# A change to a kernel

A Trainium2 kernel in raw Bass. Each change is traced through the code before it is run; then its result is given, and at the end why.

## The inputs

From the reference program:

~~~python
D_MODEL = 1024
BATCH = 1
SEQ = 256
DEPTH = 2
GRID_W = 64
CTX_LEN = 256
NORM_EPS = 1e-6
ROPE_BASE = 10000.0
NEG_INF = -1e30
A_HEADS = 8
A_KV_HEADS = 2
A_HEAD_DIM = 64
WINDOW = 128
A_BLOCK = 128
B_WIDTH = 512
B_GROUPS = 4
B_CHUNK = 128
C_HEADS = 8
C_Q_LORA = 384
C_KV_LORA = 256
C_NOPE = 64
C_ROPE = 32
C_V = 64
C_BLOCK = 128
D_WIDTH = 512
D_CONV = 3
N_EXPERTS = 16
EXPERT_FF = 1024
EC_FACTOR = 2
A_Q_W = A_HEADS * A_HEAD_DIM
A_KV_W = A_KV_HEADS * A_HEAD_DIM
EVEN_CTX_COLS = 2 * A_KV_W
EVEN_IN = EVEN_CTX_COLS + A_Q_W + 2 * B_WIDTH
EVEN_OUT = A_Q_W + B_WIDTH
ODD_CTX_COLS = C_KV_LORA + C_ROPE
ODD_IN = ODD_CTX_COLS + C_Q_LORA + 3 * D_WIDTH
ODD_OUT = C_HEADS * C_V + D_WIDTH
N_EVEN = (DEPTH + 1) // 2
N_ODD = DEPTH // 2
HEAD_DIM = 64
DIL_GROUPS = ((128, 1), (512, 4), (2048, 16))
HEADS_PER_DIL_GROUP = 4
N_HEADS_A = HEADS_PER_DIL_GROUP * len(DIL_GROUPS)
N_HEADS_B = 6
N_HEADS_C = 6
N_HEADS = N_HEADS_A + N_HEADS_B + N_HEADS_C
ROPE_THETA = 500000.0
def setup_inputs(seed=0):
    out = dict(first_inputs(seed))
    for name, value in second_inputs(seed + 1).items():
        if name != "x":
            out[name + "_2"] = value
    return out
def setup_inputs(seed=0):
    import zlib
    import numpy as np
    out = dict(_drawn_inputs(seed))
    spreads = {}
    factors = {'mod_b': 3.142,
     'norm2_g': 2.799,
     'ev_sink': 8.0,
     'ev_sgu_norm_g': 4.486,
     'od_q_norm_g': 8.0,
     'od_kv_norm_g': 8.0}
    for name, (base, spread) in spreads.items():
        noise = np.random.default_rng([zlib.crc32(name.encode()), seed]).standard_normal(out[name].shape)
        drawn = base * np.exp(spread * noise) if base else spread * noise
        out[name] = jnp.asarray(drawn.astype(out[name].dtype))
    for name, factor in factors.items():
        out[name] = (out[name] * factor).astype(out[name].dtype)
    return out
~~~

## The kernel

This version passes the check below. Parts that the changes do not touch are left out, as marked.

~~~python
from contextlib import ExitStack
import itertools
import numpy as np
import concourse.bass as bass
from concourse import mybir
F32 = mybir.dt.float32
F32R = mybir.dt.float32r
ALU = mybir.AluOpType
ACT = mybir.ActivationFunctionType
AX = mybir.AxisListType
P = 128
D = 1024
SEQ = 256
TT = SEQ // P
KD = D // P
# ... lines 16 to 18 left out
SLOTS = 6
BANKS = 8
NCOL = CHUNK // KD
GRID_W = 64
N_EXP = 16
CAP = 2 * SEQ // N_EXP
PER_GROUP = P // CAP
GROUPS = N_EXP // PER_GROUP
# ... lines 27 to 32 left out
Q_LORA, KV_LORA, KR = 384, 256, 32
# ... lines 34 to 44 left out
N_FF = 8
def steps_of(n, stages):
    last = max(lag for _, lag in stages)
# ... lines 48 to 86 left out
OD_PAIRS = OD_HEADS // 2
# ... lines 88 to 119 left out
for at in (ATT_ACT, ATT_DVE):
# ... lines 121 to 138 left out
def odz_schedule():
    before = None
# ... lines 141 to 145 left out
        before = c
    yield "tail", None, None
    yield from (("z", before, t) for t in range(z_tiles("odz", before)))
# ... lines 149 to 163 left out
    return [(name, u, e, n) for e in range(2) for n in range(len(ab_banks(AB_UNITS[u])))]
def moe_schedule():
    yield "gather", 0, None
# ... lines 167 to 172 stand in the diff
                yield "gate", g, None
            yield "body", g, e
# ... lines 175 to 181 stand in the diff
TURNS_PER_LAYER = []
ALL_BANKS, GEMM_BANKS, ATT_BANKS, LAST_BANK, MID_BANKS = range(BANKS), range(0, 4), range(4, 8), range(7, 8), range(2, 6)
def _tickets():
    turns = [0] * BANKS
    at = {ALL_BANKS: 0, GEMM_BANKS: 0, ATT_BANKS: 0, LAST_BANK: 0, MID_BANKS: 0}
    def stage(name, keys, banks=ALL_BANKS):
        for k in (range(keys) if isinstance(keys, int) else keys):
            bank = banks[at[banks] % len(banks)]
            at[banks] += 1
            BANK_OF[name, k], TURN_OF[name, k] = bank, turns[bank]
            turns[bank] += 1
    def norm(name):
        stage(name, KD)
    for layer in range(2):
        streams = 2 if layer == 0 else 1
        L = str(layer)
# ... lines 198 to 252 left out
        if layer == 0:
            stage("modrow5", 4)
        stage("selT" + L, 1)
        stage("rank" + L, 1)
        for what, g, e in moe_schedule():
            if what == "gather":
# ... lines 259 to 269 stand in the diff
    at[ALL_BANKS] = 0
    norm("nmix")
    for c in QKV_ORDER:
        stage("qkv", [(c, t) for t in range(TT)], GEMM_BANKS)
    stage("merge", [(0, "gate", k, t) for k in range(3) for t in range(TT)], GEMM_BANKS)
    for piece in range(ATT_END):
        for which, name, u in ATT_EVENTS.get(piece, ()):
            stage(which, b2_tickets(which, name, u), ATT_BANKS)
    at[ALL_BANKS] = 4
    stage("merge", [(0, "branch", k, t) for k in range(3) for t in range(TT)])
    stage("merge", [(1, what, k, t) for what in ("gate", "branch") for k in range(3) for t in range(TT)])
# ... lines 281 to 284 left out
        stage(which, [(j, m) for m in range(4)] if which == "up" else [(j, t, h) for t in range(TT) for h in range(2)])
    TURNS_PER_LAYER[:] = [now - then for now, then in zip(turns, before)]
# ... lines 287 to 300 left out
def _chunks():
# ... lines 302 to 310 left out
    for n, key in enumerate(mods):
# ... lines 312 to 319 left out
    in_ring = [("moe0", k) for k in range(6 * N_EXP)] + [("odz", c) for c in ODZ_ORDER] + [("ukv", 0)]
    for key in in_ring + [("mix1", c) for c in range(2)] + [("moe1", k) for k in range(6 * N_EXP)]:
        put(key, None if key in EXTRA else next(ring.get(key[0], ring["odd"])))
    first = len(SLOT_OF)
    lap = [("qkv", c) for c in QKV_ORDER] + [("merge", c) for c in range(8)] + [("wo", c) for c in range(3)] + FF_ORDER
    assert len(lap) % SLOTS == len(lap) % len(B2_SLOTS) == 0
    CHUNK_LAP["b2"] = len(lap) // SLOTS
    for layer in range(B2_LAYERS):
        for n, key in enumerate(lap):
# ... lines 329 to 332 left out
B2_FIRST, N_CHUNKS = _chunks()
LOADS_OF = [SLOT_OF[:n + 1].count(s) for n, s in enumerate(SLOT_OF)]
QUARTERS = 4
LOADED_BY_QUARTERS, FREED_BY_QUARTERS = set(), set()
# ... lines 337 to 343 stand in the diff
def loads_of(n):
    return LOADS_OF[n]
def freed_for(n, quarter):
    before = [m for m in range(n) if SLOT_OF[m] == SLOT_OF[n]]
    if not before:
        return 0
    lent = (SLOT_OF[n] in SPARE_SLOTS) * ((n >= CHUNK_AT["moe0", 0]) + (n >= CHUNK_AT["moe1", 0]))
    still = QUARTERS - 1 - quarter if n in LOADED_BY_QUARTERS and before[-1] in FREED_BY_QUARTERS else 0
    return FREES_OF[before[-1]] + lent - still
def b2_chunk(name, k, layer):
    return CHUNK_AT[name, k] + layer * (CHUNK_LAP["b2"] * SLOTS)
# ... lines 355 to 373 left out
PIECES_PER_CHUNK = CHUNK // PIECE
# ... lines 375 to 378 left out
def fills_last(name, k, m):
    last = m == PIECES_PER_CHUNK - 1
# ... lines 381 to 394 left out
    before = None
# ... lines 396 to 408 left out
        before = (name, k)
# ... lines 410 to 415 left out
def _axial(rot):
    rows = SEQ // GRID_W
    row = np.repeat(np.arange(rows, dtype=np.float32), GRID_W)
# ... lines 419 to 424 left out
    return _rope(8, (np.arange(SEQ, dtype=np.float32)[:, None] * inv.astype(np.float32)[None, :]).astype(np.float32))
# ... lines 426 to 464 left out
EV_WEIGHTS = ((19456, 19968), (20480, 20992))
OD_WEIGHTS = ((7040, 19456), (6528, 22016))
SPARE_XN, SPARE_ZB, SPARE_CONV, SPARE_Q, SPARE_ODW, SPARE_JUNK, SPARE_RTMP = 0, 0, 3072, 3584, 5120, 6144, 6656
# ... lines 468 to 473 stand in the diff
B2_QT, B2_KT, B2_Q, B2_K = 0, 3072, 6144, 7168
B2_MASK, B2_ROPE, B2_RTMP = 19968, 21760, 21792
B2_BS, B2_BPT = 8192, 19456
# ... lines 477 to 482 left out
def program(nc, stream, base_c, small_c, ccols, x_in, modb, ev_pack, od_rope, od_pack, b2_masks, b2_rope, gains, out):
    with ExitStack() as ctx:
# ... lines 485 to 487 left out
        def sem(name):
            if name not in sems:
                sems[name] = ctx.enter_context(nc.semaphore(name))
            return sems[name]
        ring = sb("ring", [P, SLOTS, CHUNK])
# ... lines 493 to 503 left out
        slot_loaded = [sem(f"slot_loaded{s}") for s in range(SLOTS)]
        slot_free = [sem(f"slot_free{s}") for s in range(SLOTS)]
        filled_sem = [sem(f"filled{b}") for b in range(BANKS)]
        drained_sem = [sem(f"drained{b}") for b in range(BANKS)]
        def region(off, *shape):
            n = int(np.prod(shape))
            v = arena[:, off:off + n]
            if len(shape) == 2:
                return v.rearrange("p (a b) -> p a b", a=shape[0])
            if len(shape) == 3:
                return v.rearrange("p (a b c) -> p a b c", a=shape[0], b=shape[1])
            return v
        def parts(name, off, *shape):
# ... lines 517 to 524 left out
        def bank(name, key):
            return psum[BANK_OF[name, key]]
        def chunk(name, k):
            return ring[:, slot_of(CHUNK_AT[name, k]), :]
        def piece_of(name, k, m):
# ... lines 530 to 532 left out
            else:
                kts = 1 if name == "down" else 2
# ... lines 535 to 537 left out
        class Banks:
            def __init__(self, eng):
                self.eng, self.layer = eng, 0
            def turn(self, ticket, back=0):
                return TURN_OF[ticket] + (self.layer - back) * TURNS_PER_LAYER[BANK_OF[ticket]]
            def filled(self, name, key):
                self.eng.wait_ge(filled_sem[BANK_OF[name, key]], self.turn((name, key)) + 1)
            def drained(self, name, key, back=0):
                self.eng.wait_ge(drained_sem[BANK_OF[name, key]], self.turn((name, key), back) + 1)
            def vacant(self, name, key):
                if self.turn((name, key)):
                    self.eng.wait_ge(drained_sem[BANK_OF[name, key]], self.turn((name, key)))
        def frees(name, key):
            return drained_sem[BANK_OF[name, key]]
        def fills(name, key):
# ... lines 553 to 559 stand in the diff
            def add(self, ins):
                ins.then_inc(self.sem, 1)
                self.n += 1
            def sync(self):
                self.eng.wait_ge(self.sem, self.base + self.n)
# ... lines 565 to 570 left out
        bc = region(BC, 2, D)
        xn4 = region(XN, 4, D)
# ... lines 573 to 598 left out
        od_cat = region(OD_CAT, TT, D)
        moe_ht = [region(MOE_HT, KD, 512), region(MOE_HT, KD, SEQ)]
        moe_xn = region(MOE_XN, 4, D)
# ... lines 602 to 606 left out
        moe_gtst = region(MOE_GTST, 512)
        moe_xst = region(MOE_XST, 2 * KD * P)
        def moe_x(streams):
            n = KD * PER_GROUP * streams * CAP
            return moe_xst[:, 0:n].rearrange("p (k e s c) -> p k e s c", k=KD, e=PER_GROUP, s=streams)
        moe_sil = region(MOE_G, 2, 256)
# ... lines 613 to 618 stand in the diff
            v = spare_ring[:, off:off + int(np.prod(shape))]
            if len(shape) == 1:
                return v
# ... lines 622 to 626 left out
        od_xn = spare(SPARE_XN, 4, D)
# ... lines 628 to 691 left out
        def z_piece(name, c, k):
            w, rows = z_width(name, c), (k + OD_PAIRS) % KD if name == "mix1" else k
# ... lines 694 to 709 left out
        def _(sp):
# ... lines 711 to 728 left out
            rows = out.rearrange("a (t p) d -> p (a t) d", p=P)
            sp.wait_ge(sem("result0"), 1)
            sp.dma_start(rows[:, 0, :], b2_result[:, 0, :]).then_inc(sem("stored"), 16)
            sp.wait_ge(sem("result1"), 2)
            sp.dma_start(rows[:, 1, :], b2_result[:, 1, :]).then_inc(sem("stored"), 16)
            sp.wait_ge(sem("stored"), 32)
        @block.gpsimd
        def _(pool):
# ... lines 737 to 752 left out
            Banks(pool).drained("sgu", 3)
# ... lines 754 to 756 left out
            Banks(pool).drained("logit0", 0)
# ... lines 758 to 771 left out
            Banks(pool).drained("logit1", 0)
# ... lines 773 to 782 left out
        def _(pe):
# ... lines 784 to 786 left out
            def mm(o, lhsT, rhs, start, stop, sig=None):
                ins = pe.matmul(o, lhsT, rhs, start=start, stop=stop)
                if sig is not None:
                    ins.then_inc(sig, 1)
                elif owed:
                    ins.then_inc(slot_free[owed.pop(0)], 1)
# ... lines 793 to 818 left out
            def z_product(name, c, k):
# ... lines 820 to 835 left out
                for t in range(tiles):
                    width = z_width(name, c) if t < TT or name != "odz" else KV_LORA + KR
# ... lines 838 to 890 left out
            def mod_row(name, n, src, s):
                b.vacant(name, n)
                for qq in range(2):
                    at = 32 * (2 * (n % 2) + qq) + s
                    mm(bank(name, n)[:, qq * 256:(qq + 1) * 256], ident[:, at:at + 1].to_broadcast([P, P]), src, True, True,
                       fills(name, n) if qq == 1 else None)
# ... lines 897 to 900 left out
            def experts(layer):
                L = str(layer)
                streams = 2 - layer
                tiles = TT * streams
                rows = streams * CAP
                parts = P // rows
# ... lines 907 to 936 left out
                mm(o[:, 0:ne], tri_le, mkT[:, 0:ne], True, True)
                mm(o[:, ne:2 * ne], ones, mkT[:, 0:ne], True, False)
                mm(o[:, ne:2 * ne], tri_le, mkT[:, ne:2 * ne], False, True, fills("rank" + L, 0))
                width, yw = NCOL // parts, D // parts
                def gather(g):
                    pe.wait_ge(sem("hot" + L), (g + 1) * tiles)
                    for k in range(KD):
                        b.vacant("gather" + L, (g, k))
                        for s in range(streams):
                            for t in range(TT):
                                tok = s * TT + t
                                mm(bank("gather" + L, (g, k))[:, s * P:(s + 1) * P], moe_xn[:, tok, k * P:(k + 1) * P], moe_oh[:, tok, :],
                                   t == 0, t == TT - 1,
                                   fills("gather" + L, (g, k)) if (s, t) == (streams - 1, TT - 1) else None)
                def gate_turns(g):
                    pe.wait_ge(sem("gated" + L), (g + 1) * tiles)
                    b.vacant(moe, (g, "gate"))
                    for t in range(tiles):
                        turn(bank(moe, (g, "gate"))[:, t * P:(t + 1) * P], moe_gw[:, t, :],
# ... lines 956 to 970 stand in the diff
                        pe.wait_ge(sem(f"quarter{quarter}_of{n}"), 16)
                    elif quarter == 0 and (moe, at) in EXTRA:
                        x = EXTRA.index((moe, at))
# ... lines 974 to 979 left out
                def hidden(g, e, key, c):
                    at = (g * PER_GROUP + e) * 6 + c
                    xs = moe_x(streams)[:, :, e].rearrange("p k s c -> p k (s c)")
                    o = bank(moe, (g, e, key))
                    for k in range(KD):
# ... lines 985 to 990 left out
                        for q in range(parts):
                            last = k == KD - 1 and q == parts - 1
# ... lines 993 to 996 left out
                def turn_hidden(g, e, c):
                    b.drained(moe, (g, e, f"b{c}"))
                    b.vacant(moe, (g, e, f"t{c}"))
                    for j in range(width // P):
                        turn(bank(moe, (g, e, f"t{c}"))[:, j * P:(j + 1) * P], moe_g[:, c, j * P:(j + 1) * P],
                             sig=fills(moe, (g, e, f"t{c}")) if j == width // P - 1 else None)
                def down(g, e, c, kts):
                    at = (g * PER_GROUP + e) * 6 + 4 + c
                    o = bank(moe, (g, e, "y"))
                    for kt in kts:
# ... lines 1007 to 1010 left out
                        q, j = kt // (width // P), kt % (width // P)
                        lhs = moe_gtr[:, e % 2, c, j * P + q * rows:j * P + (q + 1) * rows]
                        for n in range(parts):
                            last = c == 1 and kt == 3 and n == parts - 1
                            mm(o[n * rows:(n + 1) * rows, 0:yw], lhs, moe_rows(moe, at, kt, 4)[:, n * yw:(n + 1) * yw],
                               c == 0 and kt == 0, c == 1 and kt == 3, fills(moe, (g, e, "y")) if last else None)
                        quarter_done(at, kt)
                for what, g, e in moe_schedule():
# ... lines 1019 to 1029 stand in the diff
                        hidden(g, e, "a0", 0)
                        hidden(g, e, "b0", 1)
                        hidden(g, e, "a1", 2)
                    elif what == "body":
                        turn_hidden(g, e, 0)
                        hidden(g, e, "b1", 3)
                    else:
                        down(g, e, 0, (0, 1))
                        turn_hidden(g, e, 1)
                        down(g, e, 0, (2, 3))
                        b.drained(moe, (g, e, "t1"))
                        down(g, e, 1, (0, 1, 2, 3))
# ... lines 1042 to 1079 left out
            def ev_out(u):
# ... lines 1081 to 1086 left out
                for n, kt in enumerate(ev_keys(u)):
                    for e in range(2):
                        cols = slice(64 * e, 64 * e + 64)
                        last = kt == 3
# ... lines 1091 to 1236 left out
            def od_out(u):
# ... lines 1238 to 1243 left out
                for n in range(4):
                    for e in range(2):
                        cols = slice(64 * e, 64 * e + 64)
                        mm(bank("odatt", ("o", u))[cols, 0:P], od_v[:, n, (2 * j + e) * 64:(2 * j + e + 1) * 64], od_pt[u % 2][:, e, n, :],
# ... lines 1248 to 1257 left out
            for i in range(B2_LAYERS):
                b.layer = i
                def x_turns(name, ks, ready):
                    for k in ks:
                        b.vacant(name, k)
                        for t in range(TT):
# ... lines 1264 to 1270 stand in the diff
                    x_turns("nmlp", ks, lambda k, t: b.drained("wo", (k // 3, t)))
                def split_piece(name, k, m, products):
                    p = PIECE_AT[name, k, m]
                    pe.wait_ge(sem("w_lo"), i * len(PIECES) + p + 1)
                    _, wh, wl = piece_of(name, k, m)
                    for n, (xh, xl, kt, cols, o, start, stop, ticket) in enumerate(products):
                        passes = [(xh, wh[:, kt, cols]), (xh, wl[:, kt, cols]), (xl, wh[:, kt, cols])]
                        for q, (x, w) in enumerate(passes):
# ... lines 1279 to 1283 left out
                            mm(o, x, w, start and q == 0, stop and q == 2, sig)
                    if m == PIECES_PER_CHUNK - 1:
                        used(name, k)
                def by_tokens(name, k, m, xh, xl, key, span, width):
                    out = []
                    for kt in (2 * m, 2 * m + 1):
                        for t in range(TT):
                            first, last = span(kt)
# ... lines 1292 to 1307 left out
                def columns_ready(pairs):
                    for pair in sorted(pairs):
                        for wh in range(2):
                            b.drained("qkT", (wh, pair // 4, pair % 4 // 2))
                def softmax_pair(kind, u):
# ... lines 1313 to 1315 left out
                    if kind == "s":
# ... lines 1317 to 1319 left out
                        for n, (first, end) in enumerate(ab_banks(unit)):
                            at = first
                            while at < end:
                                pair, t, kt = blocks[at]
# ... lines 1324 to 1340 left out
                    else:
# ... lines 1342 to 1347 left out
                        for r, (first, end) in enumerate(ab_rows(unit)):
                            key = (kind, u, r)
                            for m in range(first, end):
                                pair, _, kt = blocks[m]
# ... lines 1352 to 1355 left out
                def stick_pair(kind, j):
                    pair = 9 + j
# ... lines 1358 to 1388 left out
                for c in QKV_ORDER:
                    for t in range(TT):
                        b.vacant("qkv", (c, t))
                    for m in range(PIECES_PER_CHUNK):
                        if c == QKV_ORDER[0]:
                            for k in (2 * m, 2 * m + 1):
                                b.drained("nmix", k)
# ... lines 1396 to 1447 left out
                def down_ff(j):
# ... lines 1449 to 1452 left out
                    for m in range(PIECES_PER_CHUNK):
                        last = m == PIECES_PER_CHUNK - 1
# ... lines 1455 to 1458 left out
                def down_last(j):
# ... lines 1460 to 1467 left out
                    for n, (t, m, h) in enumerate(order):
                        if m not in [before[1] for before in order[:n]]:
                            pe.wait_ge(sem("w_lo"), i * len(PIECES) + PIECE_AT["down", j, m] + 1)
                        _, wh, wl = piece_of("down", j, m)
                        k, rows, cols = j % 2 * 4 + m, slice(t * P, (t + 1) * P), slice(h * 512, (h + 1) * 512)
# ... lines 1473 to 1485 left out
        def _(act):
            b = Banks(act)
            squares = [0]
            def copy(o, i, sig=None):
                ins = act.activation(o, i, ACT.Copy)
                if sig is not None:
                    ins.then_inc(sig, 1)
            def root(v, width, sig):
                act.activation(v, v, ACT.Sqrt, bias=eps, scale=1.0 / width).then_inc(sig, 1)
# ... lines 1495 to 1498 left out
            def square_sums(x, junk, tiles, ready, which=None):
# ... lines 1500 to 1502 left out
                for t in which or range(tiles):
# ... lines 1504 to 1507 left out
                    root(ss[:, t:t + 1], D, sem("root"))
# ... lines 1509 to 1516 left out
            def norm_split(half, pieces):
# ... lines 1518 to 1527 left out
                def high(k):
                    b.drained("n1_0", k)
                    copy(z_hi[:, k, :], z_tokens[:, k % 4, :], sem("z_tok_hi"))
# ... lines 1531 to 1538 left out
            def stream_split(name, s, tok, halves=range(2)):
                cols = slice(s * SEQ, (s + 1) * SEQ)
                for half in halves:
# ... lines 1542 to 1549 left out
                    for k in range(4 * half, 4 * half + 4):
                        b.drained(name, k // 2)
                        copy(z_hi[:, k, cols], z_tokens[:, k % 4, cols], sem("z_tok_hi"))
# ... lines 1553 to 1555 left out
            def z_split(name, c, k):
# ... lines 1557 to 1568 left out
                copy(high, src, sem("z_w_hi"))
            def mod_row(name, n):
                b.filled(name, n)
                dst = bc[:, n // 2, :].rearrange("p (c q j) -> p q c j", c=2, q=4)[:, 2 * (n % 2):2 * (n % 2) + 2]
                copy(dst, bank(name, n)[:, :].rearrange("p (q c j) -> p q c j", q=2, c=2), frees(name, n))
            def experts(layer):
                L = str(layer)
                moe = "moe" + L
                streams = 2 - layer
                tiles = TT * streams
                rows = streams * CAP
                parts = P // rows
                width = NCOL // parts
                b.drained("logitT" + L, 0)
                act.activation(lge[:, 0:tiles * N_EXP], lg[:, 0:tiles * N_EXP], ACT.Exp).then_inc(sem("lgt_exp"), 1)
                if layer == 0:
# ... lines 1585 to 1593 stand in the diff
                            b.filled(moe, (g, e, f"a{c}"))
                            act.activation(moe_sil[:, c, 0:width], bank(moe, (g, e, f"a{c}"))[:, 0:width], ACT.Silu)\
                                .then_inc(frees(moe, (g, e, f"a{c}")), 1)
                    elif what == "down":
                        for c in range(2):
                            b.filled(moe, (g, e, f"t{c}"))
                            copy(moe_gtr[:, e % 2, c, 0:width], bank(moe, (g, e, f"t{c}"))[:, 0:width], frees(moe, (g, e, f"t{c}")))
# ... lines 1601 to 1605 left out
            def ev_z_out(c):
                for t in range(4 if c < 2 else TT):
                    b.filled("evz", (c, t))
                    dst = (ev_u[:, t, :], ev_v[:, t, :], ev_vkq[:, t, 0:512], ev_vkq[:, t, 512:768])[c]
                    act.activation(dst, bank("evz", (c, t))[:, 0:z_width("evz", c)],
                                   ACT.Gelu_apprx_tanh if c < 2 else ACT.Copy).then_inc(frees("evz", (c, t)), 1)
# ... lines 1612 to 1629 left out
            def after_slot(p):
# ... lines 1631 to 1647 left out
                if p in CAT_HEADS:
# ... lines 1649 to 1651 left out
                    copy(z_hi[:, k, :], ev_ot[:, k, :], sem("cat_hi"))
                for k in CAT_TURNS.get(p, ()):
                    b.filled("cat0", k)
                    copy(z_hi[:, k, :], bank("cat0", k)[:, :], sem("cat_hi"))
                if p in GATE_ROWS:
                    act.wait_ge(sem("cat_lo"), EV_PAIRS)
                    mod_row("modrow0", GATE_ROWS[p])
# ... lines 1659 to 1662 left out
                    z_split(*Z_PIECES[p + EARLY_SPLIT])
                after_slot(p)
            square_sums(X, region(MIX_JUNK, 1, D), 4, lambda t: act.wait_ge(sem("x_mix"), 4 + t + 1))
# ... lines 1666 to 1674 stand in the diff
            n_sq = [0]
            def lora_squares(parts):
                for src, col in parts:
# ... lines 1678 to 1726 left out
            copy(od_kt[0][64:OD_DIM, :, :], bank("odkrT", 0)[64:OD_DIM, :].unsqueeze(1).to_broadcast([KR, 4, 512]), sem("od_kr_copied"))
# ... lines 1728 to 1734 left out
            for k in range(KD - OD_PAIRS):
                b.filled("cat1", k)
                copy(c1_hi[:, k, :], bank("cat1", k)[:, 0:SEQ], sem("cat_hi"))
            for kind, u, step in od_steps(OD_LAGS_ACT):
# ... lines 1739 to 1754 left out
                else:
                    b.filled("odatt", ("o", u))
                    copy(c1_hi[:, KD - OD_PAIRS + j, t * P:(t + 1) * P], bank("odatt", ("o", u))[:, 0:P], sem("od_out_hi"))
# ... lines 1758 to 1767 left out
            for i in range(B2_LAYERS):
# ... lines 1769 to 1774 left out
                def roots(at):
                    act.wait_ge(sem("b2_sq"), n_squares[0])
                    root(ss[:, at:at + TT], D, sem("b2_root"))
                def x_ready(t):
                    if i == 0:
                        x_done(act, 1, t)
                    else:
                        for h in range(2):
                            b.drained("down", (N_FF - 1, t, h), 1)
                def split_weights(name, k, m):
# ... lines 1785 to 1795 left out
                    copy(high, src, sem("w_hi"))
# ... lines 1797 to 1802 left out
                def attention(kind, name, u):
# ... lines 1804 to 1841 left out
                    else:
# ... lines 1843 to 1846 left out
                        copy(o_hi[:, half, :], b2_ocat[:, half, :], sem("ocat_hi"))
# ... lines 1848 to 1858 left out
                for what, name, k, m in split_order(ATT_CHUNKS + MLP_CHUNKS):
                    if what == "piece":
                        split_weights(name, k, m)
                        if (name, k, m) == ("qkv", QKV_ORDER[0], 3):
                            token_squares(X, region(B2_JUNK1, TT, D), 0, x_ready)
                            if i == 0:
                                act.wait_ge(sem("b2_xg"), TT)
                                token_squares(region(B2_XG, TT, D), region(B2_JUNK1, TT, D), TT, lambda t: act.wait_ge(sem("b2_sq"), t + 1))
                            roots(0)
                        elif (name, k, m) == ("qkv", QKV_ORDER[1], 1) and i == 0:
                            act.wait_ge(sem("b2_sums"), 1)
                            root(ss[:, TT:2 * TT], D, sem("b2_root"))
# ... lines 1871 to 1889 left out
                    elif what == "out" and name == "up":
                        for n in range(PIECES_PER_CHUNK):
# ... lines 1892 to 1894 left out
                            copy(b2_part[:, n, :], bank("up", (k, n))[:, SEQ:2 * SEQ], sem("b2_part"))
                    elif what == "late" and name == "up":
                        for n in range(2):
                            act.wait_ge(sem("b2_squared"), i * (2 * N_FF) + 2 * k + n + 1)
                            at = k % 2 * 4 + 2 * n
                            copy(o_hi[:, at:at + 2, :], b2_sq[:, n, :].rearrange("p (m q) -> p m q", m=2), sem("hidden_hi"))
# ... lines 1901 to 1905 left out
                    elif what == "late" and (name, k) == ("wo", 2):
                        token_squares(X, region(B2_JUNK2, TT, D), 0, lambda t: [b.drained("wo", (c, t)) for c in range(3)])
                        roots(0)
            junk, last = region(B2_JUNK2, TT, D), N_FF - 1
            n = squares[0]
            warm_up(warm[0])
            for h in range(2):
                b.drained("down", (last, 0, h))
            act.activation(junk[:, 0, :], X[:, 0, :], ACT.Square, accum_out=ss[:, 0:1]).then_inc(sem("sq"), 1)
            act.wait_ge(sem("sq"), n + 1)
            root(ss[:, 0:1], D, sem("root"))
            b.drained("down", (last, 1, 0))
            act.activation(junk[:, 1, 0:512], X[:, 1, 0:512], ACT.Square, accum_out=ss[:, 1:2]).then_inc(sem("sq"), 1)
            act.wait_ge(sem("sq"), n + 2)
            act.activation(ss[:, 1:2], ss[:, 1:2], ACT.Identity, bias=eps, scale=1.0 / D).then_inc(sem("sq"), 1)
            act.wait_ge(sem("gained"), 1)
            act.wait_ge(sem("last_rstd"), 1)
            act.activation(b2_result[:, 0, :], b2_result[:, 0, :], ACT.Copy, scale=rstd[:, 0:1]).then_inc(sem("result0"), 1)
            b.drained("down", (last, 1, 1))
            act.activation(junk[:, 1, 512:D], X[:, 1, 512:D], ACT.Square, accum_out=ss[:, 2:3]).then_inc(sem("sq"), 1)
            act.wait_ge(sem("sq"), n + 4)
            act.activation(ss[:, 2:3], ss[:, 2:3], ACT.Sqrt, bias=ss[:, 1:2], scale=1.0 / D).then_inc(sem("root"), 1)
            act.wait_ge(sem("gained"), 2)
            act.wait_ge(sem("last_rstd"), 2)
            act.activation(b2_result[:, 1, 0:512], b2_result[:, 1, 0:512], ACT.Copy, scale=rstd[:, 1:2]).then_inc(sem("result1"), 1)
        @block.vector
        def _(dve):
# ... lines 1933 to 2008 left out
            def add_gated(name, key, gate, x, tmp, width, sig=None):
                b.filled(name, key)
                dve.tensor_tensor(tmp[:, 0:width], bank(name, key)[:, 0:width], gate, ALU.mult).then_inc(frees(name, key), 1)
# ... lines 2012 to 2017 left out
            def mix_add(name, c, t):
                cols = slice(c * 512, (c + 1) * 512)
                tmp = mix_tmp[name == "mix1"]
                add_gated(name, (c, t), bc[:, t // TT, cols], X[:, t, cols], tmp[:, t % 2], 512, sem("x_mix"))
            def cat_low(layer, k, whole, width, sig):
                high, low = (c1_hi, c1_lo) if layer else (z_hi, z_lo)
                dve.wait_ge(sem("cat_hi"), KD * layer + k + 1)
                dve.tensor_tensor(low[:, k, 0:width], whole, high[:, k, 0:width].bitcast(F32), ALU.subtract).then_inc(sig, 1)
# ... lines 2026 to 2034 left out
            def combine_add(layer, g, n):
                name, t, c = f"comb{layer}", n // 2, n % 2
                x = X[:, t, c * 512:(c + 1) * 512]
                b.filled(name, (g, n))
                if g:
                    b.drained(name, (g - 1, n))
                dve.tensor_tensor(x, x, bank(name, (g, n))[:, :], ALU.add).then_inc(frees(name, (g, n)), 1)
            def experts(layer):
                L = str(layer)
                moe = "moe" + L
                streams = 2 - layer
                tiles = TT * streams
                rows = streams * CAP
                parts = P // rows
                width = NCOL // parts
# ... lines 2050 to 2080 left out
                yw = D // parts
                by_expert = lambda v: v.rearrange("p (e c) -> p e c", e=PER_GROUP)
                slots = iota.unsqueeze(1).to_broadcast([P, PER_GROUP, CAP])
                def one_hot(g):
                    for weigh in (False, True):
                        if weigh and g:
                            b.filled(moe, (g - 1, "gate"))
                        for tok in range(tiles):
# ... lines 2089 to 2094 left out
                            else:
                                dve.tensor_tensor(hot, spread(pos), slots, ALU.is_equal).then_inc(sem("hot" + L), 1)
                def gathered(g):
                    for k in range(KD):
                        b.filled("gather" + L, (g, k))
                        for s in range(streams):
                            ks = k * streams + s
                            ins = dve.tensor_scalar(moe_x(streams)[:, k, :, s, :], by_expert(bank("gather" + L, (g, k))[:, s * P:(s + 1) * P]),
                                                    scale[:, ks:ks + 1], shift[:, ks:ks + 1], ALU.mult, ALU.add)
                        ins.then_inc(frees("gather" + L, (g, k)), 1)
                def product(g, e, c):
                    b.filled(moe, (g, e, f"b{c}"))
                    b.drained(moe, (g, e, f"a{c}"))
                    dve.tensor_tensor(moe_g[:, c, 0:width], moe_sil[:, c, 0:width], bank(moe, (g, e, f"b{c}"))[:, 0:width], ALU.mult)\
                        .then_inc(frees(moe, (g, e, f"b{c}")), 1)
                def gated_out(g, e):
                    b.filled(moe, (g, e, "y"))
                    rows_of = slice(e * CAP, (e + 1) * CAP)
                    for s in range(streams):
                        for n in range(parts):
                            at, cols = n * rows + s * CAP, slice(n * yw, (n + 1) * yw)
# ... lines 2116 to 2121 stand in the diff
                one_hot(0)
# ... lines 2123 to 2138 stand in the diff
                            one_hot(g + 1)
                for t in range(TT):
                    x_done(dve, layer, t)
            scaled(X, xn4, 4, 4)
# ... lines 2143 to 2152 left out
            def ev_divide(u):
                cols, n = slice(2 * u, 2 * u + 2), len(ev_keys(u)) * P
# ... lines 2155 to 2300 left out
                    dve.wait_ge(sem("conv_done"), t + 1)
            for what, c, k in odz_schedule():
                if what == "w":
                    if not early_split("odz", c, k):
# ... lines 2305 to 2311 stand in the diff
                        stream_split("n1c", 1, 16, [CTX_SPLITS[k]])
                    if c == 3 and k in LORA_SCALES:
                        if k == LORA_SCALES[0]:
                            dve.wait_ge(sem("lora_root"), 2)
# ... lines 2316 to 2387 left out
            for i in range(B2_LAYERS):
# ... lines 2389 to 2396 left out
                def down_add(k, t, h):
                    b.filled("down", (k, t, h))
                    if k:
                        b.drained("down", (k - 1, t, h))
                    x = X[:, t, h * 512:(h + 1) * 512]
                    dve.scalar_tensor_tensor(out=x, in0=bank("down", (k, t, h))[:, :], scalar=mlp_scale[:, t:t + 1], in1=x,
                                             op0=ALU.mult, op1=ALU.add).then_inc(frees("down", (k, t, h)), 1)
                def final_gain():
                    dve.wait_ge(sem("fg_in"), 16)
                    for t in range(TT):
                        dve.tensor_tensor(region(B2_XG, TT, D)[:, t, :], X[:, t, :], final_g[0], ALU.mult).then_inc(sem("b2_xg"), 1)
# ... lines 2408 to 2515 left out
                def branch(c, n):
                    for t in range(TT):
                        gate, key = (c, "gate", n, t), (c, "branch", n, t)
                        b.filled("merge", key)
                        b.drained("merge", gate)
# ... lines 2521 to 2586 left out
            last, gain_row = N_FF - 1, final_g[1]
# ... lines 2588 to 2590 left out
            for h in range(2):
                b.drained("down", (last, 0, h))
# ... lines 2593 to 2596 left out
            b.drained("down", (last, 1, 0))
# ... lines 2598 to 2602 left out
            b.drained("down", (last, 1, 1))
# ... lines 2604 to 2608 left out
def _lay_out(a):
# ... lines 2610 to 2616 left out
    def columns(name, w, width=NCOL, first=0):
# ... lines 2618 to 2626 left out
    for layer in range(2):
        columns(f"mod{layer}", a["mod_w"][layer])
        at = CHUNK_AT[f"moe{layer}", 0]
# ... lines 2630 to 2642 left out
    per = CHUNK_LAP["b2"] * SLOTS
# ... lines 2644 to 2653 left out
        at = 0
# ... lines 2655 to 2662 left out
    rows = lambda v: np.broadcast_to(v.reshape(1, -1), (P, v.size))
# ... lines 2664 to 2692 left out
~~~

## The check

Each version is built for the chip and then run in the instruction-level simulator with its race detector on. The run must end, and the outputs must be finite and agree with the reference within bounds. A version can fail by a data race, a semaphore race, a deadlock, NaN or inf, wrong values, a read of memory that it has not written, or a refusal by the build. The simulator fills memory that was never written with NaN and refuses most reads of bytes that still belong to an earlier tile.

## Change 1, to the kernel above

~~~diff
--- before.py
+++ after.py
@@ -167,6 +167,8 @@
     for g in range(GROUPS):
         for e in range(PER_GROUP):
             yield "head", g, e
+            if (g, e) == (GROUPS - 1, PER_GROUP - 1):
+                yield "comb", g, None
             if e == 0:
                 if g:
                     yield "comb", g - 1, None
@@ -175,7 +177,7 @@
             if e == PER_GROUP - 1 and g < GROUPS - 1:
                 yield "gather", g + 1, None
             yield "down", g, e
-    yield "comb", GROUPS - 1, None
+    yield "last", GROUPS, None
 FF_ORDER = pipeline(N_FF, [("up", 0), ("down", 1)])
 BANK_OF = {}
 TURN_OF = {}
@@ -259,11 +261,12 @@
                 stage("gather" + L, [(g, k) for k in range(KD)])
             elif what == "gate":
                 stage("moe" + L, [(g, "gate")])
-            elif what == "comb":
-                if layer == 0 and g == GROUPS - 1:
-                    stage("modrow1", 4, ATT_BANKS)
+            elif what in ("comb", "last"):
+                if layer == 0 and what == "last":
                     at[ALL_BANKS] = 0
                 stage("comb" + L, [(g, m) for m in range(2 * TT * streams)])
+                if layer == 0 and what == "comb" and g == GROUPS - 1:
+                    stage("modrow1", 4)
             else:
                 stage("moe" + L, [(g, e, k) for k in (("a0", "b0", "a1") if what == "head" else ("t0", "b1") if what == "body" else ("y", "t1"))])
     before = list(turns)
@@ -337,7 +340,7 @@
 for L in range(2):
     in_order = [CHUNK_AT[f"moe{L}", k] for k in range(6 * N_EXP) if (f"moe{L}", k) not in EXTRA]
     FREED_BY_QUARTERS.update(in_order[:2])
-    LOADED_BY_QUARTERS.update(in_order[SLOTS:SLOTS + 2] + in_order[-1:])
+    LOADED_BY_QUARTERS.update(in_order[SLOTS:SLOTS + 2] + in_order[-2:])
 FREES_OF = [sum(QUARTERS if m in FREED_BY_QUARTERS else 1 for m in range(n + 1) if SLOT_OF[m] == s) for n, s in enumerate(SLOT_OF)]
 def slot_of(n):
     return SLOT_OF[n]
@@ -468,6 +471,7 @@
 MOE_XN, MOE_HT, MOE_YST, MOE_OH, MOE_AFF = 0, 4096, 4096, 8192, 22528
 MOE_GW, MOE_XST, MOE_G, MOE_GTR, MOE_GTST = 8704, 17408, 19456, 20480, 21504
 MOE_W = 22016
+MOE_LAST = (6144, 6400, 6912)
 MIX_TMP, MIX_JUNK = 7168, 8192
 OD_KT, OD_ZA, OD_ZC, OD_CQT, OD_CKVT, OD_KRS, OD_ROPE = (2048, 7808), 4096, 5440, 6016, 6784, 9856, 10880
 OD_QT, OD_S, OD_PT, OD_SHIFT, OD_CONVW, OD_RTMP, OD_CAT = 15360, 4096, (9856, 21504), 19968, 20480, 4096, 13312
@@ -553,7 +557,7 @@
             return filled_sem[BANK_OF[name, key]]
         def x_done(eng, layer, t):
             for c in range(2):
-                Banks(eng).drained(f"comb{layer}", (GROUPS - 1, 2 * t + c))
+                Banks(eng).drained(f"comb{layer}", (GROUPS, 2 * t + c))
         class Steps:
             def __init__(self, eng, semaphore):
                 self.eng, self.sem, self.base, self.n = eng, semaphore, 0, 0
@@ -613,6 +617,7 @@
         moe_g = region(MOE_G + 512, 2, 256)
         moe_gtr = region(MOE_GTR, 2, 2, 256)
         moe_yst = region(MOE_YST, 2, D)
+        last_gates, last_y, last_scale = (region(at, width) for at, width in zip(MOE_LAST, (SEQ, 512, 512)))
         mix_tmp = [region(at, 2, 512) for at in (MIX_TMP, MIX1_TMP)]
         spare_ring = ring[:, len(B2_SLOTS):SLOTS, :].rearrange("p a b -> p (a b)")
         def spare(off, *shape):
@@ -956,15 +961,33 @@
                              sig=fills(moe, (g, "gate")) if t == tiles - 1 else None)
                 def combine(g):
                     b.drained(moe, (g, "gate"))
+                    n_in = PER_GROUP - (g == GROUPS - 1)
+                    slots = slice(0, n_in * CAP)
                     for n in range(2 * tiles):
                         t, c = n // 2, n % 2
                         if n == 0 and streams == 2:
-                            pe.wait_ge(sem("gated_x"), (g + 1) * PER_GROUP)
+                            pe.wait_ge(sem("gated_x"), g * PER_GROUP + n_in)
                         elif n == (2 * TT if streams == 2 else 0):
-                            b.drained(moe, (g, PER_GROUP - 1, "y"))
+                            b.drained(moe, (g, n_in - 1, "y"))
                         b.vacant("comb" + L, (g, n))
-                        mm(bank("comb" + L, (g, n))[:, :], moe_gtst[:, t * P:(t + 1) * P],
-                           moe_yst[:, t // TT, c * 512:(c + 1) * 512], True, True, fills("comb" + L, (g, n)))
+                        mm(bank("comb" + L, (g, n))[:, :], moe_gtst[slots, t * P:(t + 1) * P],
+                           moe_yst[slots, t // TT, c * 512:(c + 1) * 512], True, True, fills("comb" + L, (g, n)))
+                def last_combine(g):
+                    b.drained(moe, (GROUPS - 1, "gate"))
+                    b.drained(moe, (GROUPS - 1, PER_GROUP - 1, "y"))
+                    name = "comb" + L
+                    for n in range(2 * tiles):
+                        b.vacant(name, (g, n))
+                    in_bank = 512 // yw
+                    for pair in range(0, 2 * tiles, 4):
+                        for turn_of in range(in_bank):
+                            for n in range(pair, pair + 4):
+                                t, c = n // 2, n % 2
+                                h = (turn_of + t) % in_bank
+                                first = (c * in_bank + h) * rows + (t // TT) * CAP
+                                r = slice(first, first + CAP)
+                                mm(bank(name, (g, n))[:, h * yw:(h + 1) * yw], last_gates[r, t % TT * P:(t % TT + 1) * P], last_y[r, 0:yw],
+                                   True, True, fills(name, (g, n)) if turn_of == in_bank - 1 else None)
                 def quarter_in(at, quarter):
                     n = CHUNK_AT[moe, at]
                     if quarter and n in LOADED_BY_QUARTERS:
@@ -1019,11 +1042,13 @@
                     if what == "gather":
                         gather(g)
                     elif what == "comb":
+                        combine(g)
                         if layer == 0 and g == GROUPS - 1:
                             for n in range(4):
                                 v = 2 + 3 * (n // 2)
                                 mod_row("modrow1", n, mrow[:, 2 * v * P:(2 * v + 2) * P], 0)
-                        combine(g)
+                    elif what == "last":
+                        last_combine(g)
                     elif what == "gate":
                         gate_turns(g)
                     elif what == "head":
@@ -1264,7 +1289,7 @@
                             ready(k, t)
                             turn(bank(name, k)[:, t * P:(t + 1) * P], X[:, t, k * P:(k + 1) * P], sig=fills(name, k) if t == TT - 1 else None)
                 if i == 0:
-                    x_turns("nmix", range(KD), lambda k, t: b.drained("comb1", (GROUPS - 1, 2 * t + k // 4)))
+                    x_turns("nmix", range(KD), lambda k, t: b.drained("comb1", (GROUPS, 2 * t + k // 4)))
                 else:
                     x_turns("nmix", range(KD), lambda k, t: b.drained("down", (N_FF - 1, t, k // 4), 1))
                 def nmlp_turns(ks):
@@ -1585,9 +1610,26 @@
                     act.wait_ge(sem("x_mix"), 8)
                     for n in range(4):
                         mod_row("modrow5", n)
+                def last_rows(g):
+                    if layer:
+                        b.drained("modrow1", 3)
+                    else:
+                        b.drained("modrow5", 3)
+                    yw = D // parts
+                    for q in range(4):
+                        r, s, n = slice(q * CAP, (q + 1) * CAP), q % streams, q // streams
+                        copy(last_gates[r, :], bank(moe, (g, "gate"))[P - CAP:P, s * SEQ:(s + 1) * SEQ])
+                        act.activation(last_scale[r, 0:yw], bc[r, s if streams == 2 else 1, n * yw:(n + 1) * yw], ACT.Copy)\
+                            .then_inc(sem("last_scale"), 1)
                 for what, g, e in moe_schedule():
+                    if what == "comb" and (layer, g) == (0, GROUPS - 1):
+                        b.drained(moe, (g, PER_GROUP - 2, "y"))
+                        for n in range(4):
+                            mod_row("modrow1", n)
                     if what == "gate":
                         b.filled(moe, (g, "gate"))
+                        if g == GROUPS - 1:
+                            last_rows(g)
                         copy(moe_gtst[:, 0:tiles * P], bank(moe, (g, "gate"))[:, 0:tiles * P], frees(moe, (g, "gate")))
                     elif what == "head":
                         for c in range(2):
@@ -1666,9 +1708,6 @@
             b.drained("modcol0", 1)
             norm_out("n2_0", moe_ht[0], 4, A2[0], B2[0])
             experts(0)
-            b.drained("moe0", (GROUPS - 1, PER_GROUP - 1, "y"))
-            for n in range(4):
-                mod_row("modrow1", n)
             square_sums(X, od_xn, 4, lambda t: x_done(act, 0, t), range(TT))
             b.drained("modcol1", 0)
             stream_split("n1x", 0, 8)
@@ -2116,6 +2155,11 @@
                             ins = dve.tensor_tensor(moe_yst[rows_of, s, cols], bank(moe, (g, e, "y"))[at:at + CAP, 0:yw],
                                                     bc[rows_of, s if streams == 2 else 1, cols], ALU.mult)
                         ins.then_inc(sem("gated_x") if s < streams - 1 else frees(moe, (g, e, "y")), 1)
+                def last_out():
+                    key = (GROUPS - 1, PER_GROUP - 1, "y")
+                    b.filled(moe, key)
+                    dve.wait_ge(sem("last_scale"), 4 * layer + 4)
+                    dve.tensor_tensor(last_y[:, 0:yw], bank(moe, key)[:, 0:yw], last_scale[:, 0:yw], ALU.mult).then_inc(frees(moe, key), 1)
                 def combined(g):
                     for n in range(2 * tiles):
                         combine_add(layer, g, n)
@@ -2123,16 +2167,18 @@
                 for what, g, e in moe_schedule():
                     if what == "gather":
                         gathered(g)
-                    elif what == "comb" and (layer, g) == (0, GROUPS - 1):
+                    elif what == "last" and layer == 0:
                         for n in range(2 * TT):
                             combine_add(layer, g, n)
                         scaled(X, od_xn, 4, 12, range(TT))
-                    elif what == "comb":
+                    elif what in ("comb", "last"):
                         combined(g)
                     elif what == "head":
                         product(g, e, 0)
                     elif what == "body":
                         product(g, e, 1)
+                    elif what == "down" and (g, e) == (GROUPS - 1, PER_GROUP - 1):
+                        last_out()
                     elif what == "down":
                         gated_out(g, e)
                         if e == 1 and g < GROUPS - 1:
@@ -2305,7 +2351,7 @@
                         z_split("odz", c, k)
                     if c == 1:
                         for n in CTX_ADDS.get(k, ()):
-                            combine_add(0, GROUPS - 1, n)
+                            combine_add(0, GROUPS, n)
                         if k in CTX_SCALES:
                             scaled(X, od_xn, 4, 12, [CTX_SCALES[k]])
                     if c == 2 and k in CTX_SPLITS:
~~~

### Trace

1. Hunks in diff order.
- moe_schedule: `comb` of group 3 moves between head(3,3) and body(3,3), and a new `last` event closes the layer.
- _tickets: `comb` (4, m) keys are added, and modrow1 moves from ATT_BANKS to ALL_BANKS.
- LOADED_BY_QUARTERS: `in_order[-2:]` replaces `[-1:]`.
- MOE_LAST: arena 6144..7424 for last_gates, last_y and last_scale.
- x_done, nmix and CTX_ADDS use key GROUPS.
- PE: combine takes 96 rows for group 3, last_combine is new, and modrow1 follows combine.
- ACT: last_rows is new, and modrow1 moves inside experts(0), removing a wait on (3,3,"y") and its four mod_rows.
- DVE: last_out replaces gated_out(3,3).

2. Constants: CAP = 32, PER_GROUP = 4, GROUPS = 4. Layer 0: streams 2, rows 64, parts 2, yw 512. Layer 1: streams 1, rows 32, parts 4, yw 256.

3. Do tickets match issue order? Tickets near the end: head(3,3) a0,b0,a1; comb (3,0..7); modrow1 0..3; t0,b1; y,t1; comb (4,0..7) from bank 0. PE issues head, combine(3), mod_row x4, body, down, last_combine. The orders agree. Dropping modrow1 from ATT_BANKS removes 4 steps from a cycle of 4, so its later bank choices do not shift. ALL_BANKS is reset to 0 before the last 8, as before. Layer 1 gains four tickets and resets before nmix.

4. Can the order deadlock? Let a0 take bank p in layer 0. The combs take p+3..p+10, so the last three need a0,b0,a1 drained. ACT drains a0 and a1 in its head branch, DVE drains b0 in product(3,3,0), and both precede their comb branch. modrow1 reuses the banks of comb 0..3, which DVE empties in combined(3). ACT waits for `(g, PER_GROUP - 2, "y")`, drained by gated_out(3,2), then for modrow1, filled before PE reaches body. t0 and t1 copies come after on ACT, and PE needs them only after modrow1. No cycle.

5. gated_x: one increment per gated_out in layer 0. combine(0) waits for 4, combine(1) for 8, combine(3) for 12+3 = 15. gated_out(3,2) is the 15th and last. n = 4 waits for (3,2,"y"). Layer 1 waits for that at n = 0. Rows 0..95 of moe_yst and moe_gtst are written by then.

6. Is bc overwritten while needed? modrow1 writes bc after (3,2,"y") is drained, and expert (3,3) formerly read bc. Now last_out reads last_scale instead, copied by ACT at gate(3), ahead of the gate release that PE waits for before it fills modrow1. The removed (3,3,"y") wait guarded bc only on the printed lines; square_sums still waits on x_done with the new key.

7. Row layout. down writes part n, stream s at partition n*rows + s*32. Layer 0: q = 0,1,2,3 gives (s,n) = (0,0),(1,0),(0,1),(1,1), partitions 0,32,64,96. Layer 1: s = 0, n = q, also 32q. last_scale takes `bc[r, s or 1, n*yw:...]`, the column range gated_out used. last_gates takes gate rows 96..127, expert 3's slots, columns s*256 on. All 128 partitions are written. The copies move 32 partitions from start 96 to a start of 32q, quadrant to quadrant. last_out has one PSUM and one SBUF input, so the one-PSUM-input rule holds.

8. last_scale semaphore: 4 per layer, waited at 4 and 8 by DVE, with one producer. last_gates copies carry no increment, but the following ACT copy into moe_gtst carries `frees(moe, (g, "gate"))`, and PE waits for that. The Trainium skill's GPSIMD caution about unordered cores does not concern ACT.

9. last_combine, layer 0: in_bank 1. n=0: row 0; n=1: row 64; n=4 (t=2): row 32; n=7: row 96. Each bank gets one full-width matmul, columns t%2*128 of last_gates. The values match.

10. last_combine, layer 1: in_bank 2. Turn 0: n=0 h0 row 0, n=1 h0 row 64, n=2 h1 row 32, n=3 h1 row 96. Turn 1: n=0 h1 row 32, n=1 row 96, n=2 row 0, n=3 row 64. Do two row tiles write one bank at once? The Trainium skill's PSUM page names that as a collision. Bank n=0's second matmul uses row tile 32, still streaming n=2's first matmul. That one was issued after n=0's first and is of equal length, and the TensorE page has matmuls ending in program order, so n=0's first is past by then. n=2's second uses tile 0, now free, but it is issued after n=0's second, which had to follow n=2's first out of tile 32. The rotation `(turn_of + t) % in_bank` separates them. The second start=True clears written-bits, not the first half's data.

11. DVE adds comb (3,n) in combined(3), then (4,n). In layer 0, n 0..3 comes in the `last` branch and 4..7 through CTX_ADDS with GROUPS. combine_add waits for (g-1,n). Each contribution enters X once.

12. Arena 6144..7424: moe_yst ends at 6144 and moe_oh begins at 8192. moe_ht[0] reaches 8192, but the logits read it long before gate(3), and PE order plus filled(gate) covers that. mix_tmp at 7168 is finished by x_mix = 8. Later OD regions at 6016 and 6784 are filled from PE results issued after last_combine. The B2 junk addresses are left out, so an early write in that range while layer 1's last matmuls run cannot be checked.

13. Quarters: the last two non-EXTRA chunks are now loaded by quarters, and waits are keyed per chunk. Their predecessors are not in FREED_BY_QUARTERS, so freed_for does not change. The added names raise the semaphore count by last_scale plus about six quarters; the total cannot be formed.

14. Slot frees: mm without sig pops `owed`. In layer 0 the modrow1 matmuls no longer follow down(3,3), and last_combine signals on every matmul, so chunk 95's release slips past last_combine. Layer 1 already lived with such a delay. The slot order of odz is left out, so a block there is possible but unsupported.

15. Forecast: counts, layouts and orders close. The riskiest new access is the pair of row-tiled writes into one bank in layer 1, closed by `h = (turn_of + t) % in_bank`. The remainder is hidden addresses and the semaphore total. A pass is expected.

Verdict before the run: it passes the check (chance of passing: 75 in 100).

### Result

The version failed with a data race.

~~~text
PsumBankConflict: PSUM bank conflict (core 0): PE WRITE(bank7) and the earlier PE WRITE(bank7) both use PSUM bank 7, partitions 0-31, and nothing orders them: the earlier instruction is PE instruction #6663 and engine PE is only synchronized with PE instructions through #6662. PSUM collision: two Tensor Engine matmuls from different row tiles (stationary operands at SBUF partitions 0 and 32, tiling mode 32x128) write the same PSUM bank quadrant (partitions 0-127 and 0-127) without ordering. The PE array runs different row tiles of one tiling mode concurrently; on trn2 this is NRT error 1004 (PSUM_COLLISION) at 4 or more fp32 columns per matmul and silently wrong sums at 1-2 columns.
Prior Instruction I-8879 :  PE Matmult wait:S[drained2]>=65 out=[dt.float32@bank7_set:[[512, 128], [1, 256]]] in=[dt.float32@arena_set+6400:[[22668, 32], [1, 256]], dt.float32@arena_set+6144:[[22668, 32], [1, 128]]] start_tensor_calc=True stop_tensor_calc=True tile_size=(32, 128) tile_position=(0, 0)  update:S[slot_free2]++1
Current Instruction I-8883 :  PE Matmult out=[dt.float32@bank7_set+256:[[512, 128], [1, 256]]] in=[dt.float32@arena_set+731776:[[22668, 32], [1, 256]], dt.float32@arena_set+731520:[[22668, 32], [1, 128]]] start_tensor_calc=True stop_tensor_calc=True tile_size=(32, 128) tile_position=(32, 0)  update:S[filled7]++1
~~~

## Trying a fix

The message names two PE matmuls into bank 7. The earlier, I-8879, has operands at arena 6400 and 6144, row tile (0, 0). The later, I-8883, starts 32 partitions down (731776 = 32 * 22668 + 6400), row tile (32, 0), and writes column 256 on. In layer 1 that is `last_combine` at n = 0: turn 0 reads row 0, turn 1 reads row 32, and `h` picks the other half. Step 10 relied on issue order and on the rotation, but neither is a wait between row tiles. All four banks have this pair; layer 0 has `in_bank` 1 and none. The repair tried here makes turn 1 wait for completion of turn 0. `gated_x` can carry it: layer 0 leaves it at 15, PE has waited for that, and no printed line raises it in layer 1.

~~~diff
--- before.py
+++ after.py
@@ -982,4 +982,6 @@
                     for pair in range(0, 2 * tiles, 4):
                         for turn_of in range(in_bank):
+                            if turn_of:
+                                pe.wait_ge(sem("gated_x"), N_EXP - 1 + 4 * turn_of)
                             for n in range(pair, pair + 4):
                                 t, c = n // 2, n % 2
@@ -988,5 +990,5 @@
                                 r = slice(first, first + CAP)
                                 mm(bank(name, (g, n))[:, h * yw:(h + 1) * yw], last_gates[r, t % TT * P:(t % TT + 1) * P], last_y[r, 0:yw],
-                                   True, True, fills(name, (g, n)) if turn_of == in_bank - 1 else None)
+                                   True, True, fills(name, (g, n)) if turn_of == in_bank - 1 else sem("gated_x"))
                 def quarter_in(at, quarter):
                     n = CHUNK_AT[moe, at]
~~~

Four turn-0 matmuls raise `gated_x` from 15 to 19, and PE waits for 19 before turn 1, so every bank's second row tile follows completion of its first. No semaphore is added. Turn 0 no longer pops `owed`, so that release moves past `last_combine`, as in the passing kernel it came after the last `combine`. The risks are a left-out use of `gated_x` and a later hidden write to arena 6144..7424; neither looks likely enough to overturn a pass. Chance of passing: 77 in 100.

The patched version passed the check.

The run confirms that turn 1 behind a completed turn 0 is enough in the simulator; the patched version was not run on a chip. The patch cures the fault. One wait for all four is slightly more than a bank needs, since each second half needs only its own first. Sharing `gated_x` relied on left-out lines not raising it. No other printed place needs the same wait.

## Why change 1 failed

The rule is in the message and in the Trainium skill's PSUM page: different row tiles must not access one bank at the same time, and software must synchronise them. Before the change, `combine` wrote each bank with one matmul over all 128 rows, so no bank got writes from two row tiles. If the two overlap, the chip raises error 1004 at 256 columns. Whether these two, with three matmuls between them, would overlap is not run.

The trace in hindsight. Step 10 went wrong. It found the exact pair and the rule, then closed it: "n=0's first is past by then" and "The rotation `(turn_of + t) % in_bank` separates them." The Trainium skill's TensorE page reports matmuls of different tiles starting about 4 ns apart and ending in program order, which does not say that the first has ended before a later one starts. The argument about equal length and an occupied tile 32 was an inferred timing. Step 15 repeated the false closure.

Step 14's "Layer 1 already lived with such a delay" has support in the printed lines: before the change, layer 1's `combine(GROUPS - 1)` followed the last `down` and passed `fills(...)` on every matmul. In the failing version layer 1's turn-0 matmuls passed `None` and could pay owed `slot_free` increments, as the message shows. The patched version signals on every matmul of `last_combine`, so the delay of the passing kernel is back there, and it passed.

To carry over. When a change makes two matmuls of one tiling mode with stationary operands at different 32-row starts write the same PSUM bank quadrant, look for a completion wait or an explicit drain between them; spacing by other matmuls or disjoint columns does not order them.
